# A change to a kernel

A Trainium2 kernel in raw Bass. Each change is traced through the code before it is run; then its result is given, and at the end why.

## The inputs

From the reference program:

~~~python
D_MODEL = 1024
BATCH = 1
SEQ = 256
DEPTH = 2
GRID_W = 64
CTX_LEN = 256
N_EVEN = (DEPTH + 1) // 2
N_ODD = DEPTH // 2
N_MOD = 6
FNET_GROUPS = 4
FNET_GROUP_DIM = 128
FNET_WIDTH = FNET_GROUPS * FNET_GROUP_DIM
NA_HEADS = 8
NA_HEAD_DIM = 64
NA_WIDTH = NA_HEADS * NA_HEAD_DIM
NA_KH_MAX = 8
NA_KW = 16
EVEN_IN_WIDTH = FNET_WIDTH + 3 * NA_WIDTH
EVEN_MIX_WIDTH = FNET_WIDTH + NA_WIDTH
GQA_Q_HEADS = 12
GQA_KV_HEADS = 3
GQA_HEAD_DIM = 64
GQA_Q_WIDTH = GQA_Q_HEADS * GQA_HEAD_DIM
GQA_KV_WIDTH = GQA_KV_HEADS * GQA_HEAD_DIM
Q_BLOCK = 128
ROPE_THETA = 10000.0
S5_GROUPS = 16
S5_GROUP_DIM = 16
S5_WIDTH = S5_GROUPS * S5_GROUP_DIM
S5_STATE = 64
S5_DT_MIN = 0.001
S5_DT_MAX = 0.1
ODD_IN_WIDTH = GQA_Q_WIDTH + 2 * GQA_KV_WIDTH + S5_WIDTH
ODD_MIX_WIDTH = GQA_Q_WIDTH + S5_WIDTH
D_FF_DENSE = 2816
N_EXPERTS = 8
TOP_K = 2
D_FF_EXPERT = 3584
EPS = 1e-6
NEG_INF = -1e30
kernel_name = 'hybrid_fourier_natten_gqa_s5_moe_dit'
~~~

The reference program's inputs, by name, type and shape:

~~~text
x: float32 [1, 256, 1024]
c: float32 [1, 1024]
ctx: float32 [1, 256, 1024]
c_ctx: float32 [1024]
ev_mod_w: float32 [1, 1024, 6144]
ev_mod_b: float32 [1, 6144]
ev_norm_mix: float32 [1, 1024]
ev_norm_ffn: float32 [1, 1024]
ev_w_in: float32 [1, 1024, 2048]
ev_q_gain: float32 [1, 64]
ev_k_gain: float32 [1, 64]
ev_rpb: float32 [1, 8, 15, 31]
ev_w_out: float32 [1, 1024, 1024]
ev_ffn_w1: float32 [1, 1024, 2816]
ev_ffn_w3: float32 [1, 1024, 2816]
ev_ffn_w2: float32 [1, 2816, 1024]
od_mod_w: float32 [1, 1024, 6144]
od_mod_b: float32 [1, 6144]
od_norm_mix: float32 [1, 1024]
od_norm_ffn: float32 [1, 1024]
od_w_in: float32 [1, 1024, 1408]
od_q_gain: float32 [1, 64]
od_k_gain: float32 [1, 64]
od_s5_a_re: float32 [1, 2, 16, 64]
od_s5_a_im: float32 [1, 2, 16, 64]
od_s5_log_step: float32 [1, 2, 16]
od_s5_b_re: float32 [1, 2, 16, 64, 16]
od_s5_b_im: float32 [1, 2, 16, 64, 16]
od_s5_c_re: float32 [1, 2, 16, 16, 64]
od_s5_c_im: float32 [1, 2, 16, 16, 64]
od_s5_d: float32 [1, 256]
od_s5_glu_w: float32 [1, 256, 256]
od_s5_glu_b: float32 [1, 256]
od_w_out: float32 [1, 1024, 1024]
od_router_w: float32 [1, 1024, 8]
od_router_b: float32 [1, 8]
od_exp_w1: float32 [1, 8, 1024, 3584]
od_exp_w3: float32 [1, 8, 1024, 3584]
od_exp_w2: float32 [1, 8, 3584, 1024]
~~~

## The kernel

This version passes the check below. Parts that the changes do not touch are left out, as marked.

~~~python
from contextlib import ExitStack
import numpy as np
import concourse.bass as bass
from concourse import mybir
F32 = mybir.dt.float32
F32R = mybir.dt.float32r
I32 = mybir.dt.int32
ALU = mybir.AluOpType
ACT = mybir.ActivationFunctionType
AX = mybir.AxisListType.X
P = 128
D = 1024
DC = D // P
SEQ = CTX = 256
GRID_W = 64
LAT_TILES, TILES = SEQ // P, (SEQ + CTX) // P
TOK = SEQ + CTX
HD = 64
NA_HEADS, NA_KW, NA_DR = 8, 16, 15
ROWS = SEQ // GRID_W
# ... lines 21 to 23 left out
UNITS = 2 * PAIRS
# ... lines 25 to 28 left out
EPS = 1e-6
RPB_PAD = 127
RING, HALVES, HALF = 3, 6, 2048
# ... lines 32 to 38 stand in the diff
W13_SLOTS, W2_SLOTS = EC // 2, EC // 4
GATHER_AT = 8
E_UNITS = 2 * (W13_SLOTS + W2_SLOTS)
AHEAD = 3
F_UNITS = 2 * (UP_SLOTS + DOWN_SLOTS)
# ... lines 44 to 52 stand in the diff
ROUND = 12582912.0
LN2_PARTS = (0.693359375, float(np.log(2) - 0.693359375))
TURN_PARTS = (6.28125, 0.0019340515136718750, float(2 * np.pi - 6.28125 - 0.0019340515136718750))
def constants():
    c = np.zeros((P, C_ALL), np.float32)
    i = np.arange(P)
    c[i, C_ID + i] = 1.0
    c[i, C_REV + P - 1 - i] = 1.0
    c[:, C_TRI:C_TRI + P] = i[:, None] < i[None, :]
    c[:, C_ONE:C_ONE + P] = 1.0
    c[:, C_IOTA:C_IOTA + P] = i[None, :]
    q, k = (i % GRID_W)[:, None], np.arange(GRID_W)[None, :]
    start = np.clip(q - NA_KW // 2, 0, GRID_W - NA_KW)
    c[:, C_MASK:C_MASK + GRID_W] = np.where((k >= start) & (k < start + NA_KW), 0.0, -1e30)
    freq = 10000.0 ** (-np.arange(HD // 4, dtype=np.float32) / np.float32(HD // 4))
    for t in range(LAT_TILES):
        tok = t * P + i
        ang = np.concatenate([(tok // GRID_W)[:, None].astype(np.float32) * freq,
                              (tok % GRID_W)[:, None].astype(np.float32) * freq], 1).astype(np.float32)
# ... lines 72 to 77 stand in the diff
    ang = 2 * np.pi * ((n[:, None] * n[None, :]) % SEQ) / SEQ
    tok = np.concatenate([np.cos(ang), np.sin(ang)], 1).reshape(2, P, 2 * SEQ).transpose(1, 0, 2)
    n = np.arange(P)
    ang = 2 * np.pi * ((n[:, None] * n[None, :]) % P) / P
    ch = np.concatenate([np.cos(ang), -np.sin(ang)], 1) / np.sqrt(SEQ * P)
    return np.concatenate([tok.reshape(P, 4 * SEQ), ch], 1).astype(np.float32)
def build(nc, a, out):
    ctx = ExitStack()
    with ctx:
        def sb(name, shape, dt=F32):
            return ctx.enter_context(nc.sbuf_tensor(name, shape, dt))
        def sem(name):
            return ctx.enter_context(nc.semaphore(name))
        bank = [ctx.enter_context(nc.psum_tensor(f"bank{i}", [P, 512], F32)) for i in range(8)]
        with nc.sbuf_tensor("ring", [P, HALVES, HALF], F32) as ring:
            pass
# ... lines 94 to 100 stand in the diff
        with ExitStack() as mixing:
            def mix(name, shape, dt=F32):
                return mixing.enter_context(nc.sbuf_tensor(name, shape, dt))
            S = mix("S", [P, 6656])
            HT = mix("HT", [P, 4096])
            B = mix("B", [P, FC * TOK])
        with ExitStack() as dense:
            def ffn(name, shape, dt=F32):
                return dense.enter_context(nc.sbuf_tensor(name, shape, dt))
            GF = ffn("GF", [P, 2, D])
# ... lines 111 to 113 left out
            with nc.sbuf_tensor("gTr", [P, 2, max(FG), TOK], F32R) as gTr:
                pass
            xnf = ffn("xnf", [P, TILES, D])
        with ExitStack() as moe:
            def exp(name, shape, dt=F32):
                return moe.enter_context(nc.sbuf_tensor(name, shape, dt))
# ... lines 120 to 122 left out
            sile = exp("sile", [P, 2, 256])
            gTe = exp("gTe", [P, SEQ])
# ... lines 125 to 131 stand in the diff
        rstd = sb("rstd", [P, TILES])
        hss = sb("hss", [P, QH])
        nmax = sb("nmax", [P, 4])
        rsum = sb("rsum", [P, 4])
# ... lines 136 to 141 stand in the diff
        oT = B[:, 2048:2048 + DC * TOK].rearrange("p (c t) -> p c t", c=DC)
        G = S[:, 0:2 * D].rearrange("p (s d) -> p s d", s=2)
        mrow = S[:, 4096:5120].rearrange("p (b n) -> p b n", b=2)
# ... lines 145 to 148 left out
        dft = S[:, 5120:6400]
# ... lines 150 to 152 left out
        pT = S[:, 2560:4608].rearrange("p (b k q) -> p b k q", b=2, k=4)
        s5v = sb("s5v", [P, 32, UNITS])
        flag = sb("flag", [P, 1], I32)
# ... lines 156 to 172 left out
        lo = [S[:, 1024 + 256 * i:1280 + 256 * i].rearrange("p (u n) -> p u n", u=UNITS) for i in range(2)]
        hi = [S[:, 512 * i:512 + 512 * i].rearrange("p (u n) -> p u n", u=UNITS) for i in range(2)]
# ... lines 175 to 186 left out
        ye = B[:, 8448:9472]
        G2 = B[:, 9472:10496]
# ... lines 189 to 196 stand in the diff
        coef_ready, square_sum, xn_ready, xn_turned, ht_act, ht_dve = (
            sem("coef_ready"), sem("square_sum"), sem("xn_ready"), sem("xn_turned"), sem("ht_act"), sem("ht_dve"))
        in_psum, in_copied, in_squared, in_summed, in_normed, head_ready = (
            sem("in_psum"), sem("in_copied"), sem("in_squared"), sem("in_summed"), sem("in_normed"), sem("head_ready"))
        qk_turned, qk_act, qk_dve = sem("qk_turned"), sem("qk_act"), sem("qk_dve")
        four_a, four_t, four_b, four_o = sem("four_a"), sem("four_t"), sem("four_b"), sem("four_o")
        bias_landed = [sem("bias0_landed"), sem("bias1_landed")]
        bias_ready, bias_used = sem("bias_ready"), sem("bias_used")
        scores, row_max, exp_done, prob_ready, prob_turned, pt_ready, o_psum, o_ready = (
            sem("scores"), sem("row_max"), sem("exp_done"), sem("prob_ready"), sem("prob_turned"),
            sem("pt_ready"), sem("o_psum"), sem("o_ready"))
        gate_psum, gate_ready = sem("gate_psum"), sem("gate_ready")
        res_psum, res_gated, res_done = sem("res_psum"), sem("res_gated"), sem("res_done")
        up_silu, g_full, g_hi, g_lo = sem("up_silu"), sem("g_full"), sem("g_hi"), sem("g_lo")
        ht_hi, ht_lo = sem("ht_hi"), sem("ht_lo")
        mean_ready, root_ready = sem("mean_ready"), sem("root_ready")
        s5_rden, s5_raw, s5_c, s5_bbar, s5_turned, s5_bt_act, s5_bt_dve = (
            sem("s5_rden"), sem("s5_raw"), sem("s5_c"), sem("s5_bbar"), sem("s5_turned"),
            sem("s5_bt_act"), sem("s5_bt_dve"))
        s5_table, s5_bu, s5_bu_used, s5_s, s5_y = (
            sem("s5_table"), sem("s5_bu"), sem("s5_bu_used"), sem("s5_s"), sem("s5_y"))
        y5_ready, y5_gelu, glu_landed, glu_psum, glu_sig, ssm_ready = (
            sem("y5_ready"), sem("y5_gelu"), sem("glu_landed"), sem("glu_psum"), sem("glu_sig"), sem("ssm_ready"))
        logits, top_gap, top_exp, sel_ready, ranks, flag_ready = (
            sem("logits"), sem("top_gap"), sem("top_exp"), sem("sel_ready"), sem("ranks"), sem("flag_ready"))
        pick_ready, gpick_turned, gta_act, gta_dve = (
            sem("pick_ready"), sem("gpick_turned"), sem("gta_act"), sem("gta_dve"))
        e_gather, xf_act, xf_dve, xe_hi, xe_lo, e_silu, e_gated, e_turned, heT_hi, heT_lo = (
            sem("e_gather"), sem("xf_act"), sem("xf_dve"), sem("xe_hi"), sem("xe_lo"), sem("e_silu"),
            sem("e_gated"), sem("e_turned"), sem("heT_hi"), sem("heT_lo"))
        y_act, y_dve, e_scatter, e_added, gte_ready = (
            sem("y_act"), sem("y_dve"), sem("e_scatter"), sem("e_added"), sem("gte_ready"))
        final_ready, halves_reused = sem("final_ready"), sem("halves_reused")
        out_done = sem("out_done")
# ... lines 231 to 233 left out
        def slot(i):
            return ring[:, 2 * (i % RING):2 * (i % RING) + 2, :].rearrange("p h n -> p (h n)")
        def wait_slot(eng, i):
            for h in (2 * i, 2 * i + 1):
                eng.wait_ge(half_landed[h % HALVES], 16 * (h // HALVES + 1))
        F_ORDER, F_SLOTS = [], []
        for q, ks in enumerate(FG):
            for n in range(sum(FG[:q]) // 2, sum(FG[:q + 1]) // 2):
                F_SLOTS.append(("up", n))
                F_ORDER += [("up", n, m) for m in range(2)]
            for d in range(2):
# ... lines 245 to 256 stand in the diff
                return unit_done, 2 * (i - S_FFN + 1)
            if i < S_OUT_O:
                return in_psum, 16 + [2, 4, 8, 12][i - S_IN_O]
            return res_psum, 8 + 2 * (i - S_OUT_O + 1)
        IN_JOBS = [(n, t) for n in range(4) for t in range(LAT_TILES if n < 2 else TILES)]
        ATTN_E = 4 * NA_HEADS
# ... lines 263 to 272 stand in the diff
            return xnf if q == 1 else xn
        GATES = [(0, M_G1, 2), (0, M_G2, 2), (1, M_G1, 1), (1, M_G2, 1)]
        qT, kT = hT[:, 0:4], hT[:, 4:8]
        def even_jobs():
            jobs = []
            for h in range(NA_HEADS):
                rows = slice(64 * (h % 2), 64 * (h % 2) + HD)
                for t in range(2):
                    jobs.append((qT[rows, h // 2, t * P:(t + 1) * P], kT[rows, h // 2, :], TOK,
                                 [hn[:, 3, k, h * HD:(h + 1) * HD] for k in range(4)], h % 2, h, 0))
            for h in range(NA_HEADS):
                rows = slice(64 * (h % 2), 64 * (h % 2) + HD)
                for t in range(2, 4):
                    jobs.append((qT[rows, h // 2, t * P:(t + 1) * P], kT[rows, h // 2, SEQ:], CTX,
                                 [hn[:, 3, 2 + k, h * HD:(h + 1) * HD] for k in range(2)], h % 2, h, 1))
            return jobs
        EVEN_JOBS = even_jobs()
        ODD_JOBS = [(qTo[64 * (h % 2):64 * (h % 2) + HD, h // 2, t * P:(t + 1) * P],
                     kTo[64 * (h % 2):64 * (h % 2) + HD, h // 4, :], TOK,
                     [vn[:, k, (h // 4) * HD:(h // 4 + 1) * HD] for k in range(4)], h % 2, h, 0)
# ... lines 293 to 295 left out
        def _(sp):
            def load(i, w, n=HALF):
                if i >= RING:
                    sp.wait_ge(*read(i - RING))
# ... lines 300 to 311 stand in the diff
                if what[0] == "up":
                    load(S_FFN + j, a["ffn_up"][what[1]])
                else:
                    load(S_FFN + j, a["ffn_down"][2 * what[1] + what[2]], FG[what[1]] // 2 * 512)
            for n, (_, w_) in enumerate(IN_COLS):
                load(S_IN_O + n, a["od_in"][n], w_ * DC // 2)
            for n in range(2):
                load(S_OUT_O + n, a["od_out"][n])
# ... lines 320 to 344 left out
                sp.wait_ge(final_ready, 2 * (t + 1))
                sp.dma_start(out[0, t * P:(t + 1) * P, :], X[:, t, :]).then_inc(out_done, 16)
# ... lines 347 to 388 stand in the diff
                pe.wait_ge(xn_ready, sum(NORMS[i][3] for i in range(q + 1)))
                for c in range(DC):
                    k = DC * q + c
                    if k == 2:
                        pe.wait_ge(coef_ready, 1)
                    if k >= 4:
                        pe.wait_ge(ht_act if k % 2 == 0 else ht_dve, k // 2 - 1)
                    for t in range(tiles):
                        mm = pe.transpose(bank[k % 4][:, t * P:(t + 1) * P], XN(q)[:, t, c * P:(c + 1) * P], ident)
# ... lines 398 to 401 left out
            def w_in_even():
                wait_ht(0)
# ... lines 404 to 420 stand in the diff
                    if c == 0:
                        pe.wait_ge(head_ready, 4 * (n + 1))
                    if j >= 2:
                        pe.wait_ge(qk_act if j % 2 == 0 else qk_dve, j // 2)
                    for t in range(TILES):
                        mm = pe.transpose(bank[j % 2][:, t * P:(t + 1) * P],
                                          hn[:, 1 + n, t, c * P:(c + 1) * P], ident)
                    mm.then_inc(qk_turned, 1)
            def fourier():
                pe.wait_ge(in_copied, 8)
                pe.wait_ge(in_normed, 8)
                pe.wait_ge(dft_landed, 16)
                for u in range(9):
# ... lines 434 to 441 left out
                    if u >= 1:
                        v = u - 1
                        pe.wait_ge(four_t, v + 1)
                        if v >= 2:
                            pe.wait_ge(four_o, v - 1)
                        for k in range(2):
                            mm = pe.matmul(bank[6 + v % 2][:, 0:SEQ], dft[:, 1024 + k * P:1024 + (k + 1) * P],
                                           T1[:, v % 2, k * SEQ:(k + 1) * SEQ], start=(k == 0), stop=(k == 1))
                        mm.then_inc(four_b, 1)
            def attention(jobs, j0):
                n = len(jobs)
                for r in range(n + 3):
                    i = j0 + r
                    if r < n:
                        qa, ka, keys = jobs[r][0:3]
# ... lines 457 to 464 stand in the diff
                        if k >= 2:
                            pe.wait_ge(pt_ready, k - 1)
                        for c in range(jobs[r - 2][2] // P):
                            mm = pe.transpose(bank[3 + k % 2][:, c * P:(c + 1) * P],
                                              prob[:, k % 3, c * P:(c + 1) * P], ident)
                        mm.then_inc(prob_turned, 1)
                    if r >= 4 and r % 2 == 0:
                        pe_pv(jobs, r - 3, i - 3)
            def pe_pv(jobs, r, i):
                keys, vs, half = jobs[r][2], jobs[r][3], jobs[r][4]
                pe.wait_ge(pt_ready, i + 1)
                h = i // 2
# ... lines 477 to 483 stand in the diff
                layer, m, streams = GATES[q]
                k = 2 * sum(GATES[i][2] for i in range(q))
                for s in range(streams):
                    for half in range(2):
                        if k >= 1:
                            pe.wait_ge(gate_ready, k)
                        else:
                            pe.wait_ge(four_o, 8)
                        for j in range(4):
                            c = m + 4 * half + j
                            mm = pe.matmul(bank[7][:, j * P:(j + 1) * P],
                                           mod[layer][:, c, s:s + 1].to_broadcast([P, P]), ident,
# ... lines 496 to 498 left out
            def w_out(slot0, tiles, oTv, r0):
                for half in range(2):
                    wait_slot(pe, slot0 + half)
# ... lines 502 to 507 stand in the diff
                            mm = pe.matmul(bank[3 + (half * tiles + t) % 4][:, :], oTv[:, c, t * P:(t + 1) * P],
                                           w[:, c, :], start=(c == 0), stop=(c == DC - 1))
                        mm.then_inc(res_psum, 1)
            def dense_swiglu(r0):
                for u, what in enumerate(F_ORDER):
                    pe.wait_ge(split_lo, u + 1)
# ... lines 514 to 521 stand in the diff
                            q = F_ORDER[u - 1][1]
                            pe.wait_ge(res_gated, r0 + 8 * (q + 1))
                        for f in range(2):
                            for c in range(DC):
                                if u == 0 and f == 0:
                                    pe.wait_ge(ht_lo, c + 1)
                                for x, (i, j) in enumerate(PASSES):
# ... lines 529 to 531 left out
                    else:
                        q, d, kh = what[1:]
                        k0, ks = sum(FG[:q]), FG[q] // 2
                        w = [part(i, 2 * S_FFN + u, ks * 512).rearrange("p (k n) -> p k n", k=ks) for i in range(2)]
# ... lines 536 to 540 left out
                        for k in range(ks):
# ... lines 542 to 544 left out
                            for t in range(TILES):
                                for x, (i, j) in enumerate(PASSES):
                                    mm = pe.matmul(bank[t + (4 if d == 0 else 0)][:, :],
# ... lines 548 to 554 stand in the diff
            fourier()
# ... lines 556 to 562 stand in the diff
            w_out(S_OUT_E, 4, oT, 0)
            norm_turn(1)
            gate_rows(1)
            dense_swiglu(8)
            def w_in_odd():
                wait_ht(2)
                for i, (n, t) in enumerate(IN_JOBS):
# ... lines 570 to 579 left out
                    mm.then_inc(in_psum, 1)
# ... lines 581 to 648 left out
            pe.wait_ge(o_ready, len(EVEN_JOBS) // 2 + len(ODD_JOBS) // 2)
# ... lines 650 to 728 left out
            def experts(rnd):
# ... lines 730 to 734 left out
                for g in range(4):
                    for j in range(2):
                        for t in range(2):
                            mm = pe.transpose(bank[2 + g][:, (2 * j + t) * P:(2 * j + t + 1) * P],
                                              gpick[:, t, 2 * g + j, :], ident)
# ... lines 740 to 746 left out
            crowded = pe.value_load(flag[0:1, 0:1], min_val=0, max_val=1)
            with pe.If(crowded > 0):
# ... lines 749 to 761 stand in the diff
                roots[0] += 1
                act.wait_ge(mean_ready, roots[0])
                act.activation(v, v, ACT.Sqrt).then_inc(root_ready, 1)
            def squares(q):
                tiles, before = NORMS[q][3:5]
                if q == 0:
                    act.wait_ge(x_landed, 32)
# ... lines 769 to 774 left out
            def modulate(q):
                layer, sh, sc = NORMS[q][0:3]
                act.wait_ge(coef_ready, q + 1)
# ... lines 778 to 792 left out
            for j in range(16):
                n, t = divmod(j, 4)
                act.wait_ge(in_psum, j + 1)
# ... lines 796 to 831 left out
            def gate_rows(q):
                layer, m, streams = GATES[q]
# ... lines 834 to 836 left out
                if q % 2 == 0:
                    act.wait_ge(prob_turned, len(EVEN_JOBS) + (len(ODD_JOBS) if q else 0))
                for s in range(streams):
                    for half in range(2):
                        act.wait_ge(gate_psum, k + 1)
                        g = (G[:, s, :], GF[:, s, :], G[:, s, :], G2)[q]
                        act.activation(g[:, half * 512:(half + 1) * 512], bank[7][:, :],
                                       ACT.Copy).then_inc(gate_ready, 1)
                        k += 1
            attention(EVEN_JOBS, 0)
            gate_rows(0)
            def split(g, h):
                act.wait_ge(half_landed[h % HALVES], 16 * (h // HALVES + 1))
                if g >= HALVES:
# ... lines 851 to 857 stand in the diff
            modulate(1)
            gate_rows(1)
            for g in range(2, AHEAD):
                split(g, 2 * S_FFN + g)
            for u, what in enumerate(F_ORDER):
                if u + AHEAD < F_UNITS:
                    split(u + AHEAD, 2 * S_FFN + u + AHEAD)
                if what[0] == "down":
                    continue
                n, m = what[1:]
# ... lines 868 to 883 left out
            for i, (n, t) in enumerate(IN_JOBS):
                act.wait_ge(in_psum, 16 + i + 1)
                ps = bank[4 + i % 4]
                if n == 3:
                    act.activation(un[:, t, :], ps[:, 0:256], ACT.Copy).then_inc(in_copied, 1)
# ... lines 889 to 894 left out
                act.activation(sqo[:, i % 2, 0:w_], ps[:, 0:w_], ACT.Square).then_inc(in_squared, 1)
                if n == 2:
                    act.activation(vn[:, t, :], ps[:, 192:384], ACT.Copy).then_inc(in_copied, 1)
# ... lines 898 to 983 left out
        def _(dve):
            steps = [0]
            def step(ins):
                steps[0] += 1
                ins.then_inc(dve_step, 1)
                dve.wait_ge(dve_step, steps[0])
            roots = [0]
            def rsqrt_mean(o, sums, n):
                roots[0] += 1
# ... lines 993 to 1013 stand in the diff
                tiles = NORMS[q][3]
                dve.wait_ge(square_sum, sum(NORMS[i][3] for i in range(q + 1)))
                rsqrt_mean(rstd[:, 0:tiles], ss[:, 0:tiles], D)
# ... lines 1017 to 1019 left out
            def modulate(q):
                layer, sh = NORMS[q][0:2]
                for c in range(1, DC, 2):
# ... lines 1023 to 1026 left out
                    for s in range(NORMS[q][3] // 2):
                        ins = dve.tensor_scalar(dst[:, s * SEQ:(s + 1) * SEQ], bank[c % 4][:, s * SEQ:(s + 1) * SEQ],
# ... lines 1029 to 1035 left out
            def gated_sum(half_tiles, r0, banks, buf, gate, wait):
                dve.wait_ge(gate_ready, wait)
                for k, (half, t) in enumerate(half_tiles):
                    r = r0 + k
                    if buf is tmp:
# ... lines 1041 to 1043 left out
                    dve.tensor_tensor(buf[:, r % 2, :], bank[banks[k]][:, :],
                                      gate[:, t // 2, half * 512:(half + 1) * 512], ALU.mult).then_inc(res_gated, 1)
            dve.wait_ge(vec_landed, 16)
            are, aim = vec[:, V_ARE:V_ARE + 16], vec[:, V_AIM:V_AIM + 16]
            dve.tensor_tensor(s5v[:, 1, :], are, are, ALU.mult)
            step(dve.tensor_tensor(s5v[:, 2, :], aim, aim, ALU.mult))
            step(dve.tensor_tensor(s5v[:, 1, :], s5v[:, 1, :], s5v[:, 2, :], ALU.add))
            dve.reciprocal(s5v[:, 1, :], s5v[:, 1, :]).then_inc(s5_rden, 1)
            for hg in (H_EQ, H_OQ):
# ... lines 1053 to 1065 stand in the diff
                dve.wait_ge(in_summed, j - 3)
                rsqrt_mean(hss[:, 0:8], hss[:, 0:8], HD)
                dve.tensor_tensor(hn[:, n, t, :].rearrange("p (h d) -> p h d", d=HD),
# ... lines 1069 to 1074 stand in the diff
            for u in range(8):
                s, g = divmod(u, 4)
# ... lines 1077 to 1079 left out
                dve.tensor_copy(oT[:, g, s * SEQ:(s + 1) * SEQ], bank[6 + u % 2][:, 0:SEQ]).then_inc(four_o, 1)
            def attention(jobs, j0, oTv, c0):
# ... lines 1082 to 1089 stand in the diff
                        dve.wait_ge(scores, i + 1)
                        if jobs is EVEN_JOBS and s == 0:
                            dve.wait_ge(bias_ready, h + 1)
                            dve.tensor_tensor(sc[:, 0:SEQ], sc[:, 0:SEQ], bias[:, h % 2, (r % 2) * SEQ:(r % 2 + 1) * SEQ],
# ... lines 1094 to 1099 left out
                    if 1 <= r <= n:
                        k = i - 1
                        keys = jobs[r - 1][2]
# ... lines 1103 to 1106 left out
                    if r >= 5 and r % 2 == 1:
                        head_out(jobs, (r - 5) // 2, (i - 5) // 2, oTv, c0)
            def head_out(jobs, hr, h, oTv, c0):
# ... lines 1110 to 1119 stand in the diff
                dve.tensor_tensor(part(1, h, n), ring[:, h % HALVES, 0:n], part(0, h, n).bitcast(F32),
                                  ALU.subtract).then_inc(split_lo, 1)
# ... lines 1122 to 1130 left out
            for u, what in enumerate(F_ORDER):
                if u + AHEAD < F_UNITS:
                    split(u + AHEAD)
                if what[0] == "up" and what[2] == 1:
# ... lines 1135 to 1343 left out
        def _(pool):
            steps = [0]
            def step(ins):
                steps[0] += 1
                ins.then_inc(pool_step, 1)
                pool.wait_ge(pool_step, steps[0])
# ... lines 1350 to 1364 left out
            pool.wait_ge(vec_landed, 16)
# ... lines 1366 to 1413 left out
            for j in range(8):
# ... lines 1415 to 1418 left out
                pool.tensor_tensor(v, v, vec[:, V_HEAD + hg * HD:V_HEAD + (hg + 1) * HD].unsqueeze(1)
                                   .to_broadcast([P, 8, HD]), ALU.mult).then_inc(head_ready, 1)
            def load_bias(h):
                for t in range(2):
                    for q in range(2):
                        row = 2 * t + q
                        src = bass.AP(a["rpb"].tensor, (h * NA_DR + 7 - row) * RPB_PAD,
                                      [[1, GRID_W], [RPB_PAD, ROWS], [1, GRID_W]])
                        pool.dma_start(bias_raw[64 * q:64 * q + 64, h % 2, t * SEQ:(t + 1) * SEQ]
                                       .rearrange("p (r c) -> p r c", r=ROWS), src).then_inc(bias_landed[h % 2], 16)
            load_bias(0)
            for h in range(NA_HEADS):
# ... lines 1431 to 1439 left out
                pool.tensor_tensor(b, raw[:, :, ::-1], cst[:, C_MASK:C_MASK + GRID_W].unsqueeze(1)
                                   .to_broadcast([P, 2 * ROWS, GRID_W]), ALU.add).then_inc(bias_ready, 1)
# ... lines 1442 to 1520 left out
_OUTS = [((1, SEQ, D), "float32")]
def host_layout(inp):
    f = {k: np.ascontiguousarray(np.asarray(v)) for k, v in inp.items()}
# ... lines 1524 to 1530 stand in the diff
        v[:, V_MODB + 48 * q:V_MODB + 48 * q + 48] = cols(f[n][0])
    def states(x):
        return x.reshape(2, PAIRS, 2 * S5_STATE).transpose(2, 0, 1).reshape(P, UNITS)
    v[:, V_ARE:V_ARE + 16] = states(f["od_s5_a_re"][0])
    v[:, V_AIM:V_AIM + 16] = states(f["od_s5_a_im"][0])
    v[:, V_STEP:V_STEP + 16] = states(np.repeat(f["od_s5_log_step"][0][:, :, None], S5_STATE, 2))
    v[:, V_D:V_D + 2] = cols(f["od_s5_d"][0])
    v[:, V_GLUB:V_GLUB + 2] = cols(f["od_s5_glu_b"][0])
    for q, n in enumerate(("ev_q_gain", "ev_k_gain", "od_q_gain", "od_k_gain")):
        v[:, V_HEAD + HD * q:V_HEAD + HD * (q + 1)] = f[n][0][None, :]
    v[:, V_RW:V_RW + 64] = f["od_router_w"][0].reshape(DC, P, NE).transpose(1, 0, 2).reshape(P, 64)
    v[:, V_RB:V_RB + 8] = f["od_router_b"][0][None, :]
    rpb = np.zeros((NA_HEADS, NA_DR, RPB_PAD), np.float32)
    rpb[:, :, 63 - (NA_KW - 1):63 + NA_KW] = f["ev_rpb"][0][:, :, ::-1]
    bb = np.zeros((2, 2, S5_STATE, UNITS, 2, S5_DIM), np.float32)
    cc = np.zeros((2, 2, S5_STATE, UNITS, 2, S5_DIM), np.float32)
    for part, s in enumerate(("re", "im")):
        for g in range(2):
            bb[part, g, :, :, g, :] = (f[f"od_s5_b_{s}"][0].reshape(2, PAIRS, 2, S5_STATE, S5_DIM)[:, :, g]
# ... lines 1550 to 1556 stand in the diff
        for i, (at, n) in enumerate(cols):
            x[i, :, :, :n * DC // 2] = (w[:, at:at + n].reshape(2, DC // 2, P, n).transpose(0, 2, 1, 3)
                                        .reshape(2, P, n * DC // 2))
# ... lines 1560 to 1562 left out
    arrays.update(ev_mod=strips(f["ev_mod_w"][0]), ev_in=strips(f["ev_w_in"][0]), od_mod=strips(f["od_mod_w"][0]),
                  ev_out=strips(f["ev_w_out"][0]), od_out=strips(f["od_w_out"][0]),
                  od_in=slots(f["od_w_in"][0], IN_COLS))
    up = np.stack([f["ev_ffn_w1"][0], f["ev_ffn_w3"][0]])
    arrays["ffn_up"] = (up.reshape(2, DC, P, UP_SLOTS, 256).transpose(3, 0, 2, 1, 4).reshape(UP_SLOTS, 2, P, HALF))
    down = np.zeros((DOWN_SLOTS, 2, P, HALF), np.float32)
    for q, ks in enumerate(FG):
        part = f["ev_ffn_w2"][0][P * sum(FG[:q]):P * sum(FG[:q + 1])].reshape(2, ks // 2, P, 2, 512)
        down[2 * q:2 * q + 2, :, :, :ks // 2 * 512] = part.transpose(3, 0, 2, 1, 4).reshape(2, 2, P, ks // 2 * 512)
# ... lines 1572 to 1577 left out
        arrays[n] = f[n]
    return arrays
def kernel(**inputs):
# ... lines 1581 to 1583 left out
    arrays = host_layout(inputs)
# ... lines 1585 to 1590 left out
~~~

## The check

Each version is built for the chip and then run in the instruction-level simulator with its race detector on. The run must end, and the outputs must be finite and agree with the reference within bounds. A version can fail by a data race, a semaphore race, a deadlock, NaN or inf, wrong values, a read of memory that it has not written, or a refusal by the build. The simulator fills memory that was never written with NaN and refuses most reads of bytes that still belong to an earlier tile.

## Change 1, to the kernel above

~~~diff
--- before.py
+++ after.py
@@ -32,7 +32,12 @@
 FG = [6, 6, 6, 4]
 IN_COLS = [(0, 512), (512, 256), (768, 384), (1152, 256)]
 UP_SLOTS, DOWN_SLOTS = FC // 2, 2 * len(FG)
-S_MOD, S_IN_E, S_OUT_E, S_FFN = [0, 16], 12, 28, 30
+EARLY = ([("mod", s) for s in range(4)]
+         + [x for n in range(4) for x in (("in", n), ("mod", 4 + 2 * n), ("mod", 5 + 2 * n))]
+         + [("mod", s) for s in range(12, 24)])
+S_MOD = [EARLY.index(("mod", s)) for s in range(24)]
+S_IN_E = [EARLY.index(("in", n)) for n in range(4)]
+S_OUT_E, S_FFN = 28, 30
 S_IN_O = S_FFN + UP_SLOTS + DOWN_SLOTS
 S_OUT_O = S_IN_O + 4
 S_MOE = S_OUT_O + 2
@@ -44,9 +49,9 @@
 PASSES = ((0, 0), (0, 1), (1, 0))
 RES_FFN = 8 * len(FG)
 C_ID, C_REV, C_TRI, C_ONE, C_IOTA, C_MASK, C_COS, C_SIN = 0, 128, 256, 384, 512, 640, 704, 832
-C_ALL = 960
-V_COND, V_NORM, V_MODB, V_ARE, V_AIM, V_STEP, V_D, V_GLUB = 0, 16, 48, 144, 160, 176, 192, 194
-V_HEAD, V_RB, V_RW, V_ALL = 196, 452, 460, 524
+C_SEL, C_ALL = 960, 962
+V_NORM, V_MODB, V_ARE, V_AIM, V_STEP, V_D, V_GLUB = 0, 32, 128, 144, 160, 176, 178
+V_HEAD, V_RB, V_RW, V_ALL = 180, 436, 444, 508
 H_EQ, H_EK, H_OQ, H_OK = range(4)
 M_SH1, M_SC1, M_G1, M_SH2, M_SC2, M_G2 = range(0, 48, 8)
 S_R, S_PW = 21, 22
@@ -72,6 +77,8 @@
         cos, sin = np.cos(ang), np.sin(ang)
         c[:, C_COS + t * HD:C_COS + (t + 1) * HD] = np.repeat(cos, 2, 1)
         c[:, C_SIN + t * HD:C_SIN + (t + 1) * HD] = np.stack([-sin, sin], 2).reshape(P, HD)
+    for s in range(2):
+        c[s::32, C_SEL + s] = 1.0
     return c
 def dft_constants():
     n = np.arange(SEQ)
@@ -94,7 +101,7 @@
         with nc.sbuf_tensor("rest", [P, HALVES, HALF], F32R) as rest:
             pass
         sb("held_ring", [P, HALVES, HALF])
-        with nc.sbuf_tensor("rows", [P, 6 * D], F32) as rows:
+        with nc.sbuf_tensor("rows", [P, 6 * D + 2 * 32 * DC], F32) as rows:
             pass
         WR = sb("WR", [P, HALVES, HALF], F32R)
         X = sb("X", [P, TILES, D])
@@ -125,7 +132,6 @@
         sb("held", [P, 6656 + 4096 + FC * TOK])
         cst = sb("cst", [P, C_ALL])
         vec = sb("vec", [P, V_ALL])
-        silc = sb("silc", [P, DC, 2])
         mod = [sb(f"mod{i}", [P, 48, 2]) for i in range(2)]
         coef = sb("coef", [P, 4, DC, 2])
         ss = sb("ss", [P, TILES])
@@ -136,6 +142,9 @@
         rinv = sb("rinv", [P, 4])
         ident = cst[:, C_ID:C_ID + P]
         rev = cst[:, C_REV:C_REV + P]
+        fold = cst[:, C_SEL:C_SEL + 2]
+        cond = rows[:, 6 * D:6 * D + 32 * DC]
+        silc = rows[:, 6 * D + 32 * DC:6 * D + 64 * DC].rearrange("p (k s) -> p k s", s=32)
         hT = HT[:, :].rearrange("p (c t) -> p c t", c=DC)
         xn = B[:, 0:TILES * D].rearrange("p (t d) -> p t d", t=TILES)
         hn = B[:, 0:4 * TOK * 4].rearrange("p (n t c) -> p n t c", n=4, t=TILES)
@@ -189,8 +198,8 @@
         acc = X[:, 2:4, :]
         half_landed = [sem(f"half{i}_landed") for i in range(HALVES)]
         split_hi, split_lo, unit_done = sem("split_hi"), sem("split_lo"), sem("unit_done")
-        vec_landed, cst_landed, x_landed, dft_landed = (
-            sem("vec_landed"), sem("cst_landed"), sem("x_landed"), sem("dft_landed"))
+        cond_landed, vec_landed, cst_landed, x_landed, dft_landed = (
+            sem("cond_landed"), sem("vec_landed"), sem("cst_landed"), sem("x_landed"), sem("dft_landed"))
         dve_step, act_step, pool_step = sem("dve_step"), sem("act_step"), sem("pool_step")
         cond_ready, mod_psum, mod_row, mod_turned, mod_ready = (
             sem("cond_ready"), sem("mod_psum"), sem("mod_row"), sem("mod_turned"), sem("mod_ready"))
@@ -245,12 +254,9 @@
                 F_SLOTS.append(("down", q, d))
                 F_ORDER += [("down", q, d, kh) for kh in range(2)]
         def read(i):
-            if i < S_IN_E:
-                return mod_psum, i + 1
-            if i < S_MOD[1]:
-                return in_psum, 4 * (i - S_IN_E + 1)
             if i < S_OUT_E:
-                return mod_psum, 12 + i - S_MOD[1] + 1
+                what, n = EARLY[i]
+                return (mod_psum, n + 1) if what == "mod" else (in_psum, 4 * (n + 1))
             if i < S_FFN:
                 return res_psum, 4 * (i - S_OUT_E + 1)
             if i < S_IN_O:
@@ -263,10 +269,7 @@
         def unit_width(g):
             what = F_ORDER[g]
             return HALF if what[0] == "up" else FG[what[1]] // 2 * 512
-        MOD_FILL = []
-        for n in range(12):
-            cuts = (0, 4, 8) if n < 4 else (0, 3, 6, 8)
-            MOD_FILL += [(n, range(x, y)) for x, y in zip(cuts, cuts[1:])]
+        MOD_FILL = [(12 + r // 2, r % 2) for r in range(24)]
         NORMS = [(0, M_SH1, M_SC1, 4, 0), (0, M_SH2, M_SC2, 4, 8),
                  (1, M_SH1, M_SC1, 4, 8 + RES_FFN), (1, M_SH2, M_SC2, 2, 12 + RES_FFN)]
         def XN(q):
@@ -300,12 +303,8 @@
                 for h in range(2):
                     sp.dma_start(ring[:, (2 * i + h) % HALVES, 0:n],
                                  w[h, :, 0:n]).then_inc(half_landed[(2 * i + h) % HALVES], 16)
-            for n in range(12):
-                load(S_MOD[0] + n, a["ev_mod"][n])
-            for n in range(4):
-                load(S_IN_E + n, a["ev_in"][n])
-            for n in range(12):
-                load(S_MOD[1] + n, a["od_mod"][n])
+            for i, (what, n) in enumerate(EARLY):
+                load(i, a["ev_in"][n] if what == "in" else a["ev_mod"][n] if n < 12 else a["od_mod"][n - 12])
             for n in range(2):
                 load(S_OUT_E + n, a["ev_out"][n])
             for j, what in enumerate(F_SLOTS):
@@ -347,42 +346,30 @@
             sp.wait_ge(out_done, 16 * LAT_TILES)
         @block.tensor
         def _(pe):
-            def modulation():
-                pe.wait_ge(cond_ready, 1)
-                pe.wait_ge(cst_landed, 16)
-                for n in range(13):
-                    if n < 12:
-                        wait_slot(pe, n)
-                        if n >= 2:
-                            pe.wait_ge(mod_row, n - 1)
-                        w = slot(n).rearrange("p (k n) -> p k n", k=DC)
-                        for c in range(DC):
-                            mm = pe.matmul(bank[n % 2][0:2, :], silc[:, c, :], w[:, c, :],
-                                           start=(c == 0), stop=(c == DC - 1))
-                        mm.then_inc(mod_psum, 1)
-                    if n >= 1:
-                        pe.wait_ge(mod_row, n)
-                        for j in range(4):
-                            col = 8 * (n - 1) + 2 * j
-                            mm = pe.transpose(bank[2][:, col:col + 2], mrow[0:2, (n - 1) % 2, j * P:(j + 1) * P],
-                                              ident[0:2, 0:2])
-                        if n == 12:
-                            mm.then_inc(mod_turned, 1)
-            def modulation_part(n, chunks):
-                if chunks[0] == 0:
-                    if n == 0:
-                        pe.wait_ge(four_o, 8)
-                    wait_slot(pe, S_MOD[1] + n)
-                    pe.wait_ge(mod_row, 12 + n)
-                w = slot(S_MOD[1] + n).rearrange("p (k n) -> p k n", k=DC)
-                for c in chunks:
-                    mm = pe.matmul(bank[7][0:2, :], silc[:, c, :], w[:, c, :], start=(c == 0), stop=(c == DC - 1))
-                if chunks[-1] == DC - 1:
+            def modulation(s, rounds):
+                if rounds[0] == 0:
+                    wait_slot(pe, S_MOD[s])
+                    if s >= 12:
+                        pe.wait_ge(mod_row, s)
+                    elif s >= 2:
+                        pe.wait_ge(mod_row, s - 1)
+                o = bank[7 if s >= 12 else s % 2]
+                w = slot(S_MOD[s]).rearrange("p (k n) -> p k n", k=DC)
+                for i in rounds:
+                    for j in range(4):
+                        c = 4 * i + j
+                        mm = pe.matmul(o[32 * j:32 * j + 32, :], silc[:, c, :], w[:, c, :],
+                                       start=(i == 0), stop=(i == 1))
+                if rounds[-1] == 1:
                     mm.then_inc(mod_psum, 1)
-            def modulation_turn():
-                pe.wait_ge(mod_row, 24)
-                for j in range(48):
-                    mm = pe.transpose(bank[2][:, 2 * j:2 * j + 2], rows[0:2, j * P:(j + 1) * P], ident[0:2, 0:2])
+            def modulation_turn(s):
+                pe.wait_ge(mod_row, s + 1)
+                for j in range(4):
+                    src = (mrow[:, s % 2, j * P:(j + 1) * P] if s < 12 else
+                           rows[:, 512 * (s - 12) + j * P:512 * (s - 12) + (j + 1) * P])
+                    col = 8 * (s % 12) + 2 * j
+                    o = bank[2][:, col:col + 2] if s < 12 else bank[6][:, col:col + 2]
+                    mm = pe.matmul(o, src, fold, start=True, stop=True)
                 mm.then_inc(mod_turned, 1)
             def norm_turn(q):
                 tiles = NORMS[q][3]
@@ -404,17 +391,25 @@
                 for j in range(16):
                     n, t = divmod(j, 4)
                     if t == 0:
-                        wait_slot(pe, S_IN_E + n)
+                        wait_slot(pe, S_IN_E[n])
                     if j >= 4:
                         if (j - 4) // 4 in (0, 3):
                             pe.wait_ge(in_copied, j - 3)
                         else:
                             pe.wait_ge(in_normed, j - 4 - 3)
-                    w = slot(S_IN_E + n).rearrange("p (k n) -> p k n", k=DC)
+                    w = slot(S_IN_E[n]).rearrange("p (k n) -> p k n", k=DC)
                     for c in range(DC):
                         mm = pe.matmul(bank[4 + j % 4][:, :], hT[:, c, t * P:(t + 1) * P], w[:, c, :],
                                        start=(c == 0), stop=(c == DC - 1))
                     mm.then_inc(in_psum, 1)
+                    if t == 1 and n:
+                        for s in (2 * n + 2, 2 * n + 3):
+                            modulation_turn(s)
+                    if t == 3:
+                        for s in (2 * n + 4, 2 * n + 5):
+                            modulation(s, (0, 1))
+                for s in (10, 11):
+                    modulation_turn(s)
             def qk_turn_even():
                 for j in range(8):
                     n, c = divmod(j, 4)
@@ -457,8 +452,12 @@
                         if i >= 3:
                             pe.wait_ge(exp_done, i - 2)
                         pe.matmul(bank[i % 3][:, 0:keys], qa, ka, start=True, stop=True).then_inc(scores, 1)
-                        if jobs is EVEN_JOBS:
-                            modulation_part(*MOD_FILL[r])
+                        if jobs is EVEN_JOBS and r < len(MOD_FILL):
+                            if r == 0:
+                                pe.wait_ge(four_o, 8)
+                            modulation(MOD_FILL[r][0], MOD_FILL[r][1:])
+                        if jobs is EVEN_JOBS and 4 <= r < len(MOD_FILL) + 4 and r % 2 == 0:
+                            modulation_turn(10 + r // 2)
                     if 2 <= r < n + 2:
                         k = i - 2
                         pe.wait_ge(prob_ready, k + 1)
@@ -477,7 +476,7 @@
                 if h >= 2:
                     pe.wait_ge(o_ready, h - 1)
                 for k in range(keys // P):
-                    mm = pe.matmul(bank[5 + h % 2][64 * half:64 * half + HD, 0:SEQ], vs[k], pT[:, h % 2, k, :],
+                    mm = pe.matmul(bank[5][64 * half:64 * half + HD, 0:SEQ], vs[k], pT[:, h % 2, k, :],
                                    start=(k == 0), stop=(k == keys // P - 1))
                 mm.then_inc(o_psum, 1)
             def gate_rows(q):
@@ -502,6 +501,8 @@
                     w = slot(slot0 + half).rearrange("p (k n) -> p k n", k=DC)
                     for t in range(tiles):
                         r = r0 + half * tiles + t
+                        if slot0 == S_OUT_E and r == 3:
+                            pe.wait_ge(mod_ready, 1)
                         if half * tiles + t >= 4:
                             pe.wait_ge(res_gated, r - 3)
                         for c in range(DC):
@@ -514,8 +515,6 @@
                     if what[0] == "up":
                         n, m = what[1:]
                         w = [part(i, 2 * S_FFN + u).rearrange("p (k n) -> p k n", k=DC) for i in range(2)]
-                        if u == 1:
-                            pe.wait_ge(mod_ready, 1)
                         if n:
                             pe.wait_ge(up_silu if m == 0 else g_full, 2 * n)
                         if u and F_ORDER[u - 1][0] == "down":
@@ -548,7 +547,13 @@
                                                    gTr[:, i, c, t * P:(t + 1) * P], w[j][:, k, :],
                                                    start=(c == 0 and x == 0), stop=(c == FG[q] - 1 and x == 2))
                     mm.then_inc(unit_done, 1)
-            modulation()
+            pe.wait_ge(cond_ready, 1)
+            pe.wait_ge(cst_landed, 16)
+            for s in range(4):
+                modulation(s, (0, 1))
+                if s:
+                    modulation_turn(s - 1)
+            modulation_turn(3)
             norm_turn(0)
             w_in_even()
             qk_turn_even()
@@ -556,7 +561,6 @@
             pe.wait_ge(qk_act, 4)
             pe.wait_ge(qk_dve, 4)
             attention(EVEN_JOBS, 0)
-            modulation_turn()
             gate_rows(0)
             pe.wait_ge(o_ready, len(EVEN_JOBS) // 2)
             pe.wait_ge(four_o, 8)
@@ -749,13 +753,14 @@
                 experts(1)
         @block.scalar
         def _(act):
+            act.dma_start(cond, a["cond"]).then_inc(cond_landed, 16)
             act.dma_start(vec[:, :], a["vec"]).then_inc(vec_landed, 16)
             act.dma_start(cst[:, :], a["cst"]).then_inc(cst_landed, 16)
             act.dma_start(X[:, 0:2, :], a["x"][0].rearrange("(t p) d -> p t d", p=P)).then_inc(x_landed, 16)
             act.dma_start(X[:, 2:4, :], a["ctx"][0].rearrange("(t p) d -> p t d", p=P)).then_inc(x_landed, 16)
             act.dma_start(dft, a["dft"]).then_inc(dft_landed, 16)
-            act.wait_ge(vec_landed, 16)
-            act.activation(silc[:, :, :], vec[:, V_COND:V_COND + 16].rearrange("p (k s) -> p k s", s=2),
+            act.wait_ge(cond_landed, 16)
+            act.activation(silc, cond.rearrange("p (k s) -> p k s", s=32),
                            ACT.Silu).then_inc(cond_ready, 1)
             roots = [0]
             def root(v):
@@ -851,7 +856,7 @@
                     act.wait_ge(unit_done, g - HALVES + 1)
                 n = unit_width(g)
                 act.activation(part(0, h, n), ring[:, h % HALVES, 0:n], ACT.Copy).then_inc(split_hi, 1)
-            act.wait_ge(mod_turned, 2)
+            act.wait_ge(mod_turned, 24)
             for g in range(2):
                 split(g, 2 * S_FFN + g)
             squares(1)
@@ -993,21 +998,28 @@
                 dve.tensor_scalar(o, sums, 1.0 / n, EPS, ALU.mult, ALU.add).then_inc(mean_ready, 1)
                 dve.wait_ge(root_ready, roots[0])
                 step(dve.reciprocal(o, o))
-            def modulation_rows(n):
-                dve.wait_ge(mod_psum, 12 + n + 1)
-                dve.tensor_copy(rows[0:2, 512 * n:512 * (n + 1)], bank[7][0:2, :]).then_inc(mod_row, 1)
-            def modulated(layer):
-                dve.wait_ge(mod_turned, layer + 1)
-                b = vec[:, V_MODB + 48 * layer:V_MODB + 48 * layer + 48]
-                step(dve.tensor_tensor(mod[layer][:, :, :], bank[2][:, 0:96].rearrange("p (c s) -> p c s", s=2),
-                                       b.unsqueeze(2).to_broadcast([P, 48, 2]), ALU.add))
-                for q in (2 * layer, 2 * layer + 1):
+            def modulation_row(s):
+                dve.wait_ge(mod_psum, s + 1)
+                if s < 12:
+                    if s >= 2:
+                        dve.wait_ge(mod_turned, s - 1)
+                    dve.tensor_copy(mrow[:, s % 2, :], bank[s % 2][:, :]).then_inc(mod_row, 1)
+                else:
+                    dve.tensor_copy(rows[:, 512 * (s - 12):512 * (s - 11)], bank[7][:, :]).then_inc(mod_row, 1)
+            def modulated(layer, lo, hi, norms):
+                dve.wait_ge(mod_turned, 12 * layer + hi // 4)
+                b = vec[:, V_MODB + 48 * layer + lo:V_MODB + 48 * layer + hi]
+                ps = bank[6][:, 0:96] if layer else bank[2][:, 0:96]
+                step(dve.tensor_tensor(mod[layer][:, lo:hi, :],
+                                       ps[:, 2 * lo:2 * hi].rearrange("p (c s) -> p c s", s=2),
+                                       b.unsqueeze(2).to_broadcast([P, hi - lo, 2]), ALU.add))
+                for q in norms:
                     sc = NORMS[q][2]
                     gain = vec[:, V_NORM + DC * q:V_NORM + DC * q + DC]
                     step(dve.tensor_scalar(coef[:, q], mod[layer][:, sc:sc + DC, :], 1.0, None, ALU.add))
                     dve.tensor_tensor(coef[:, q], coef[:, q], gain.unsqueeze(2).to_broadcast([P, DC, 2]),
                                       ALU.mult).then_inc(coef_ready, 1)
-                dve.wait_ge(coef_ready, 2 * layer + 2)
+                dve.wait_ge(coef_ready, norms[-1] + 1)
                 if layer:
                     dve.sem_inc(mod_ready, 1)
             def normed(q):
@@ -1053,13 +1065,15 @@
                 g = vec[:, V_HEAD + hg * HD:V_HEAD + (hg + 1) * HD]
                 step(dve.tensor_scalar(g, g, HD ** -0.5, None, ALU.mult))
             normed(0)
-            for n in range(12):
-                dve.wait_ge(mod_psum, n + 1)
-                dve.tensor_copy(mrow[0:2, n % 2, :], bank[n % 2][0:2, :]).then_inc(mod_row, 1)
-            modulated(0)
+            for s in range(4):
+                modulation_row(s)
+            modulated(0, 0, 16, (0,))
             modulate(0)
             for j in range(4, 12):
                 n, t = divmod(j, 4)
+                if t == 0:
+                    for s in (2 * n + 2, 2 * n + 3):
+                        modulation_row(s)
                 dve.wait_ge(in_squared, j - 3)
                 dve.tensor_reduce(hss[:, 0:8], sq[:, j % 2, :].rearrange("p (h d) -> p h d", d=HD), AX,
                                   ALU.add).then_inc(in_summed, 1)
@@ -1069,6 +1083,9 @@
                                   bank[4 + j % 4][:, :].rearrange("p (h d) -> p h d", d=HD),
                                   hss[:, 0:8].unsqueeze(2).to_broadcast([P, 8, HD]), ALU.mult).then_inc(in_normed, 1)
                 dve.wait_ge(in_normed, j - 3)
+            for s in (8, 9, 10, 11):
+                modulation_row(s)
+            modulated(0, 16, 48, (1,))
             for j in range(1, 8, 2):
                 dve.wait_ge(qk_turned, j + 1)
                 dve.tensor_copy(hT[:, j, :], bank[1][:, :]).then_inc(qk_dve, 1)
@@ -1082,8 +1099,8 @@
                 n = len(jobs)
                 for r in range(n + 4):
                     i = j0 + r
-                    if jobs is EVEN_JOBS and 1 <= r <= n and MOD_FILL[r - 1][1][-1] == DC - 1:
-                        modulation_rows(MOD_FILL[r - 1][0])
+                    if jobs is EVEN_JOBS and 1 <= r <= len(MOD_FILL) and MOD_FILL[r - 1][1] == 1:
+                        modulation_row(MOD_FILL[r - 1][0])
                     if r < n:
                         keys, h, s = jobs[r][2], jobs[r][5], jobs[r][6]
                         sc = bank[i % 3]
@@ -1110,10 +1127,10 @@
                 half, head, s = jobs[2 * hr][4:7]
                 dve.wait_ge(o_psum, h + 1)
                 dve.tensor_copy(oTv[64 * half:64 * half + HD, c0 + head // 2, s * SEQ:(s + 1) * SEQ],
-                                bank[5 + h % 2][64 * half:64 * half + HD, 0:SEQ]).then_inc(o_ready, 1)
+                                bank[5][64 * half:64 * half + HD, 0:SEQ]).then_inc(o_ready, 1)
             attention(EVEN_JOBS, 0, oT, 4)
             halves4 = [(half, t) for half in range(2) for t in range(4)]
-            modulated(1)
+            modulated(1, 0, 48, (2, 3))
             def split(g):
                 h, n = 2 * S_FFN + g, unit_width(g)
                 dve.wait_ge(split_hi, g + 1)
@@ -1524,7 +1541,8 @@
     v = np.zeros((P, V_ALL), np.float32)
     def cols(x):
         return x.reshape(-1, P).T
-    v[:, V_COND:V_COND + 16] = np.stack([cols(f["c"][0]), cols(f["c_ctx"])], 2).reshape(P, 16)
+    cond = np.zeros((P, DC, 32), np.float32)
+    cond[:, :, 0:2] = np.stack([cols(f["c"][0]), cols(f["c_ctx"])], 2)
     for q, n in enumerate(("ev_norm_mix", "ev_norm_ffn", "od_norm_mix", "od_norm_ffn")):
         v[:, V_NORM + 8 * q:V_NORM + 8 * q + 8] = cols(f[n][0])
     for q, n in enumerate(("ev_mod_b", "od_mod_b")):
@@ -1550,7 +1568,7 @@
                                        .transpose(2, 0, 1, 3).reshape(S5_STATE, UNITS, S5_DIM))
             cc[part, g, :, :, g, :] = (f[f"od_s5_c_{s}"][0].reshape(2, PAIRS, 2, S5_DIM, S5_STATE)[:, :, g]
                                        .transpose(3, 0, 1, 2).reshape(S5_STATE, UNITS, S5_DIM))
-    arrays = {"vec": v, "cst": constants(), "dft": dft_constants(), "rpb": rpb,
+    arrays = {"cond": cond.reshape(P, 32 * DC), "vec": v, "cst": constants(), "dft": dft_constants(), "rpb": rpb,
               "s5b": bb.reshape(2, P, UNITS * 32), "s5c": cc.reshape(2, P, UNITS * 32)}
     def slots(w, cols):
         x = np.zeros((len(cols), 2, P, HALF), np.float32)
~~~

### Trace

1. Hunks in order.
- `EARLY`, `S_MOD`, `S_IN_E`: interleaved order of the 28 early ring slots.
- `C_SEL`, `V_*`: two new fold columns; `vec` repacked.
- `rows` widened by 512 columns; `cond` and `silc` move into it, and the `silc` tensor goes.
- `cond_landed` added; `read`, `MOD_FILL` and the loads redone.
- PE modulation: four 32-partition column tiles in banks 0/1 or 7; the turn is a matmul with `fold` into bank 2 or 6. Turns sit inside `w_in_even` and attention.
- PV output: bank 5 only. The `mod_ready` wait moves to `w_out`.
- ACT: waits `cond_landed`, and `mod_turned` 24.
- DVE: `modulation_row`, and `modulated` split in three. Host: `cond`.

2. Ring order. Positions: mod0-3 = 0-3, in0 = 4, mod4,5 = 5,6, in1 = 7, mod6,7 = 8,9, in2 = 10, mod8,9 = 11,12, in3 = 13, mod10,11 = 14,15, mod12-23 = 16-27. The total is 28 = `S_OUT_E`. PE consumes in that order. Load 7 waits `read(4)` = in_psum 4; load 16 waits `read(13)` = in_psum 16; load 28 waits `read(25)` = mod21, mod_psum 22. Each awaited item comes before the slot's next user on PE, so no cycle arises here.

3. Constants. `V_NORM` 0-32, `V_MODB` 32-128, then 144, 160, 176, 178, 180+256 = 436, 444, 508: no overlap. `C_SIN`+128 = 960, fold at 960-961. The host fills both through the same names.

4. Arithmetic. `c = 4 * i + j`: tile j sums chunks j and 4+j on partitions 32j..32j+31. `silc[:, c, :]` has 32 columns, so all 128 partitions of the bank are written; the columns from 2 on hold silu(0) = 0. `fold` is 1 where p mod 32 = s, so `pe.matmul(o, src, fold)` gives a [128,2] sum of the four tiles. The result is right.
Can four starts in one bank wipe each other? Start clears bits by bank and quadrant, as the Trainium skill's PSUM page states; each tile owns one quadrant. In attention rounds (0,) and (1,) are apart, but bank 7 sees nothing else between them. Start partitions 0/32/64/96 are legal column tiles. `mm.then_inc` on j = 3 covers the others: the TensorE page says matmuls complete in program order.

5. First trips. PE does mod0, mod1, turn0 (mod_row 1), mod2 (mod_row 1), turn1, mod3 (mod_row 2), turn2, turn3. DVE row 2 waits mod_turned 1 before overwriting `mrow[0]`; row 3 waits 2. `modulated(0, 0, 16, (0,))` waits 4, reading columns 0-31 of bank 2. `norm_turn(0)` writes banks 0/1 after turn3 saw mod_row 4, and bank 2 at k = 2 after `coef_ready` 1, which follows the stepped read. Ordered.

6. Does `w_in_even` deadlock?
- n=0: after j=3, mod4 needs mod_row 3 and mod5 needs 4; both met.
- n=1: j=4,5 need in_copied 1,2; turn4 needs mod_row 5. DVE does rows 4,5 before its j=4 work, needing mod_psum 5,6 and mod_turned 3,4: met. mod6 needs mod_row 5.
- n=2: j=8,9 need in_normed 1,2; turn6 needs mod_row 7. DVE reaches row 6 after j=7, fed by in_psum 8; row 6 needs mod_turned 5, row 7 needs 6: both already turned.
- n=3: j=12,13 need in_normed 5,6; turn8 needs row 8 after DVE j=11, fed by in_psum 12; it needs mod_turned 7, met. Row 10 waits mod_psum 11 and mod_turned 9; row 11 waits 12 and 10. Turns 10, 11 follow.
No cycle.

7. Bank 2 after the norm. Turns 4-11 write columns 32-95 after `wait_ht(0)`, whose body is left out; it is the place that must cover ACT's reads of bank 2. `modulated(0, 16, 48, (1,))` waits 12 and reads just those columns. Score job 2 also uses bank 2, but PE first waits `qk_dve` 4, and those copies follow the stepped read on DVE. `mod[0]` for the gates is ordered the same way.

8. `mrow` = S[4096:5120] now stays alive through `w_in_even`, on all partitions. `pT` (2560:4608) overlaps, yet it is written only after `prob_turned`, which follows turn 11 on PE. `dft` begins at 5120. The address of `sq` and of the bias buffers is in lines left out; this cannot be checked.

9. Attention. MOD_FILL has 24 entries, the even jobs 32. At r=0 PE waits four_o 8, freeing banks 6 and 7. Job r=2 starts mod13 with mod_row 13, supplied by DVE r=2 after mod_psum 13 from PE r=1. At r=4: mod14 needs mod_row 14 from DVE r=4, which needs mod_psum 14 from PE r=3; DVE r=3 needs scores 4 and exp of job 2, both from earlier PE work. Turn 12 needs mod_row 13. Middle R=14: DVE R-1 = 13 takes head (13-5)/2 = 4, whose PV is at PE r=12. Last: r=26 turns 23 and needs mod_row 24 from DVE r=24. Turns 12..23 bring mod_turned to 24.

10. Bank 5 alone for PV. Head h waits o_ready h-1, so head h-2, on the same 64 partitions, is read. Head h-1 may be read by DVE while head h is written. `half` equals h%2 through both even lists, and the 8 to 16 boundary keeps the alternation: partitions 0-63 against 64-127. The PSUM page says different quadrants of one bank may be accessed together, measured clean, and start clears only the written quadrants. Sixteen even heads keep the odd list's parity too, as far as its printed part shows. Closed by `64 * half:64 * half + HD`, although a checker coarser than the quadrant would object.

11. Bank 6 afterwards. `modulated(1, 0, 48, (2, 3))` reads it after attention. `w_out` uses bank 3+(half*tiles+t)%4, first hitting 6 at r=3, where `pe.wait_ge(mod_ready, 1)` stands. Its `sem_inc` follows the stepped read and coef_ready 4. DVE reaches it without needing `w_out`, so it does not hang. Bank 7 for `gate_rows(0)` is free because turn 23 waited mod_row 24.

12. `rows`, `cond`, `silc` lie under `WR`: 6656 columns inside 12288. ACT's first split waits mod_turned 24, later on PE than every read of `silc` and `rows`. DMA fills all of `cond`, and ACT waits `cond_landed` before Silu.
ACT lost its `vec_landed` wait: does it still read `vec`? After `coef_ready` 1 it is ordered through DVE's own `vec_landed` wait. Before that, beyond the loads and the Silu, the printed code has only squares and roots; the unseen part cannot be judged.

13. Weighing: no count or wait disagrees. The riskiest new access is PV in bank 5 beside DVE's read of the other half, closed by the disjoint quadrants and `pe.wait_ge(o_ready, h - 1)`. Next is the longer life of `mrow` beside unseen views of `S`. The forecast is a pass.

Verdict before the run: it passes the check (chance of passing: 77 in 100).

### Result

The version passed the check.

## Why change 1 passed

A near version failed with a data race:

~~~text
PsumBankConflict: PSUM bank conflict (core 0): DVE READ(bank6) and the earlier PE WRITE(bank6) both use PSUM bank 6, partitions 64-95, and nothing orders them: the earlier instruction is PE instruction #645 and engine DVE is only synchronized with PE instructions through #634.
Prior Instruction I-2154 :  PE Matmult out=[dt.float32@bank6_set+342:[[512, 128], [1, 2]]] in=[dt.float32@cst_set+960:[[962, 128], [1, 2]], dt.float32@rows_set+5504:[[6656, 128], [1, 128]]] start_tensor_calc=True stop_tensor_calc=True tile_size=(128, 128) tile_position=(0, 0)  update:S[mod_turned]++1
[cut]
~~~

From that version to this one:

~~~diff
--- before.py
+++ after.py
@@ -369,5 +369,5 @@
                            rows[:, 512 * (s - 12) + j * P:512 * (s - 12) + (j + 1) * P])
                     col = 8 * (s % 12) + 2 * j
-                    o = bank[2][:, col:col + 2] if s < 12 else bank[6][:, SEQ + col:SEQ + col + 2]
+                    o = bank[2][:, col:col + 2] if s < 12 else bank[6][:, col:col + 2]
                     mm = pe.matmul(o, src, fold, start=True, stop=True)
                 mm.then_inc(mod_turned, 1)
@@ -477,5 +477,5 @@
                     pe.wait_ge(o_ready, h - 1)
                 for k in range(keys // P):
-                    mm = pe.matmul(bank[5 + h % 2][64 * half:64 * half + HD, 0:SEQ], vs[k], pT[:, h % 2, k, :],
+                    mm = pe.matmul(bank[5][64 * half:64 * half + HD, 0:SEQ], vs[k], pT[:, h % 2, k, :],
                                    start=(k == 0), stop=(k == keys // P - 1))
                 mm.then_inc(o_psum, 1)
@@ -1010,5 +1010,5 @@
                 dve.wait_ge(mod_turned, 12 * layer + hi // 4)
                 b = vec[:, V_MODB + 48 * layer + lo:V_MODB + 48 * layer + hi]
-                ps = bank[6][:, SEQ:SEQ + 96] if layer else bank[2][:, 0:96]
+                ps = bank[6][:, 0:96] if layer else bank[2][:, 0:96]
                 step(dve.tensor_tensor(mod[layer][:, lo:hi, :],
                                        ps[:, 2 * lo:2 * hi].rearrange("p (c s) -> p c s", s=2),
@@ -1128,5 +1128,5 @@
                 dve.wait_ge(o_psum, h + 1)
                 dve.tensor_copy(oTv[64 * half:64 * half + HD, c0 + head // 2, s * SEQ:(s + 1) * SEQ],
-                                bank[5 + h % 2][64 * half:64 * half + HD, 0:SEQ]).then_inc(o_ready, 1)
+                                bank[5][64 * half:64 * half + HD, 0:SEQ]).then_inc(o_ready, 1)
             attention(EVEN_JOBS, 0, oT, 4)
             halves4 = [(half, t) for half in range(2) for t in range(4)]
~~~

The weakest place is the new turn matmuls inside even attention. They write all 128 partitions of a bank while DVE copies finished heads out of PSUM.

In the near version those turns wrote `bank[6][:, SEQ + col:SEQ + col + 2]`, and odd heads were also read from `bank[5 + h % 2]`. The message's write at element 342 is 256 + 86, so s = 22, j = 3, and `rows` column 5504 agrees. PE issues it at r = 24. The DVE read is likely head 9, copied at r = 23, whose PV was issued at PE r = 22. Nothing makes that turn wait for `o_ready` 10. Separate columns do not help: the message and the PSUM page both count by bank and 32-partition quadrant.

Here PV and its copy use only `bank[5]`. Bank 6 has no reader until `modulated(1, 0, 48, (2, 3))`, after attention; `pe.wait_ge(four_o, 8)` clears earlier readers, and `pe.wait_ge(mod_ready, 1)` holds back `w_out` at r = 3.

Sharing bank 5 is sound. Neighbouring heads alternate between partitions 0-63 and 64-127, and `pe.wait_ge(o_ready, h - 1)` orders head h after the copy of head h-2.

On a chip. No chip run of this version is shown, and a pass in the simulator leaves that open.

The trace in hindsight. The forecast was right. Steps 10 and 11 decided it: PV in alternating halves of bank 5, and bank 6 guarded before `w_out`. The trace weighed bank 5 as the main risk and did not name the bank 6 turns against head copies, though step 10's facts cover it.



Step 10's doubt about a coarser checker is settled: the message names partitions 64-95, a quadrant, and this version passed. Steps 7, 8 and 12 rested partly on left-out lines: the body of `wait_ht`, other views of `S`, and ACT's first use of `vec`. The pass settles them for the checker only.

To carry over. When matmuls are moved in among attention work, compare each one's bank and 32-partition quadrants, not its columns, with every DVE or ACT read or write of PSUM still open at that point. A bank shared by alternating heads, where a head does not wait for the copy of the head before it, needs disjoint quadrants and an order after the copy two heads back.
